# A change to a kernel

A Trainium2 kernel in raw Bass. Each change is traced through the code before it is run; then its result is given, and at the end why.

## The inputs

From the reference program:

~~~python
D_MODEL = 1024
BATCH = 1
SEQ = 512
DEPTH = 2
GRID_W = 64
CTX_LEN = 256
MIX_W = D_MODEL
DA_HEAD_DIM = 64
DA_W = MIX_W // 2
DA_HEADS = DA_W // (2 * DA_HEAD_DIM)
FN_W = MIX_W - DA_W
FN_GROUPS = 4
FN_GW = FN_W // FN_GROUPS
Q_BLOCK = 128
ROPE_THETA = 10000.0
ROPE_AXIS_DIM = DA_HEAD_DIM // 2
HY_FILTER_EMB = 33
HY_FILTER_HIDDEN = 64
HY_DECAY_TARGET = 1e-2
HY_FAST_DECAY = 0.3
HY_SLOW_DECAY = 1.5
FFN_HIDDEN = ((8 * D_MODEL // 3 + 127) // 128) * 128
N_MOD = 6
LN_EPS = 1e-5
F32 = jnp.float32
N_MIXERS = 2
N_HEADS = 8
HEAD_DIM = D_MODEL // N_HEADS
CHUNK = 64
N_GROUPS = 4
EXPERTS_PER_GROUP = 8
N_EXPERTS = N_GROUPS * EXPERTS_PER_GROUP
TOP_K = 2
D_EXPERT = D_MODEL // 2
MOE_BLOCK = 128
EPS = 1e-6
_drawn_inputs = setup_inputs
def setup_inputs(seed=0):
    out = dict(first_inputs(seed))
    for name, value in second_inputs(seed + 1).items():
        if name != "x":
            out[name + "_2"] = value
    return out
def setup_inputs(seed=0):
    import zlib
    import numpy as np
    out = dict(_drawn_inputs(seed))
    spreads = {}
    factors = {'ffn_conv_b': 3.782,
     'da_lam_q2': 2.94,
     'da_subln_g': 8.0,
     'hy_conv_b': 3.182,
     'hy_f_b1': 3.11,
     'hy_f_freq': 4.501,
     'ctx_2': 3.297,
     'c_ctx_2': 4.459,
     'onorm_a_2': 3.862}
    for name, (base, spread) in spreads.items():
        noise = np.random.default_rng([zlib.crc32(name.encode()), seed]).standard_normal(out[name].shape)
        drawn = base * np.exp(spread * noise) if base else spread * noise
        out[name] = jnp.asarray(drawn.astype(out[name].dtype))
    for name, factor in factors.items():
        out[name] = (out[name] * factor).astype(out[name].dtype)
    return out
~~~

## The kernel

This version passes the check below. Parts that the changes do not touch are left out, as marked.

~~~python
import math
from contextlib import ExitStack
import numpy as np
import concourse.bass as bass
from concourse import mybir
F32 = mybir.dt.float32
F32R = mybir.dt.float32r
I32 = mybir.dt.int32
U32 = mybir.dt.uint32
ALU = mybir.AluOpType
ACT = mybir.ActivationFunctionType
AX = mybir.AxisListType
ds = bass.ds
P = 128
D = 1024
KD = D // P
T = 512
# ... lines 18 to 21 left out
ALPHA = (2 * DEPTH) ** 0.25
# ... lines 23 to 25 left out
NT = T // P
NTC = TC // P
NTA = NT + NTC
KEYS = TC + T
SLOTS = 4
SLOT = KD * 512
EXPERTS, GROUPS, PER_GROUP = 32, 4, 8
BLOCKS = 2 * T // P + EXPERTS
# ... lines 34 to 111 left out
class Core:
    def __init__(self, nc, d, stack):
# ... lines 114 to 119 left out
        self.ps = stack.enter_context(nc.psum_tensor("psum", [P, 8, 512], F32))
        self.kept = {}
        self.stage_end = self.sem("stage_end")
# ... lines 123 to 130 left out
    def shared(self, name, n):
        if name not in self.kept:
            self.kept[name] = [self.sem(name), 0]
        s, base = self.kept[name]
        self.kept[name][1] += n
        return s, base
# ... lines 137 to 142 left out
    def view(self, at, *dims):
        n = int(np.prod(dims))
        v = self.columns(at, n)
        if len(dims) == 1:
            return v
        names = "abcde"[:len(dims)]
        return v.rearrange(f"p ({' '.join(names)}) -> p {' '.join(names)}", **dict(zip(names[:-1], dims[:-1])))
# ... lines 150 to 155 left out
    def const(self, name):
        a, n = _CONST_COLS[name]
        return self.columns(CONST0 + a, n)
# ... lines 159 to 179 left out
    def load_slab(self, sp, n):
        if n >= SLOTS:
            sp.wait_ge(self.slab_out[n % SLOTS], n // SLOTS)
# ... lines 183 to 202 left out
    def __init__(self, core):
        self.c = core
    def tensor(self, pe): pass
    def scalar(self, act): pass
# ... lines 207 to 209 left out
class Load(Stage):
    def __init__(self, core):
        super().__init__(core)
        self.loaded, _ = core.shared("loaded", 64)
    def scalar(self, act):
        c, d = self.c, self.c.d
        act.dma_start(c.view(CONST0, NCONST), d["const"]).then_inc(self.loaded, 16)
        act.dma_start(c.view(PAR0, NPAR), d["vectors"]).then_inc(self.loaded, 16)
        act.wait_ge(self.loaded, 32)
        act.dma_start(c.x, d["x_t"].rearrange("(k p) t -> p k t", p=P)).then_inc(self.loaded, 16)
        act.dma_start(c.hc, d["ctx_t"].rearrange("(k p) t -> p k t", p=P)).then_inc(self.loaded, 16)
        a, _ = PAR["c"]
        v = c.view(PAR0 + a, 32)
        act.activation(v, v, ACT.Silu)
class Loaded(Stage):
    def scalar(self, act):
        act.wait_ge(self.c.shared("loaded", 0)[0], 64)
class LoadContext(Stage):
    def __init__(self, core):
        super().__init__(core)
        self.loaded, self.base = core.shared("loaded", 16)
    def scalar(self, act):
        act.dma_start(self.c.hc, self.c.d["ctx2_t"].rearrange("(k p) t -> p k t", p=P)).then_inc(self.loaded, 16)
        act.wait_ge(self.loaded, self.base + 16)
class Modulation(Stage):
    def __init__(self, core, layer, w, bias, cond, cond_ctx, acc=None, slabs=(0, 12)):
        super().__init__(core)
        self.layer, self.bias, self.w = layer, bias, w
        self.acc = W0 if acc is None else acc
        self.first, self.slabs = slabs[0], slabs[1] - slabs[0]
        self.jobs = [[(cond, 4 * s)] + ([(cond_ctx, 48 + 4 * s)] if cond_ctx and s < 4 else []) for s in range(*slabs)]
        self.n = []
        if acc is None:
            for s in range(self.slabs):
                self.add_slab()
        self.summed, self.base = core.shared("mod_summed", self.before(self.slabs))
        self.turned, _ = core.shared("mod_turned", self.before(self.slabs))
# ... lines 247 to 249 left out
    def before(self, s):
        return sum(len(x) for x in self.jobs[:s])
    def vector_slab(self, dve, s):
# ... lines 253 to 257 left out
        for i, (cond, _) in enumerate(self.jobs[s]):
            if q + i >= 4:
                dve.wait_ge(self.turned, self.base + q + i - 3)
# ... lines 261 to 271 left out
    def tensor_slab(self, pe, s):
        c = self.c
        q = self.before(s)
        for i, (_, col) in enumerate(self.jobs[s]):
# ... lines 276 to 279 left out
            ins.then_inc(self.turned, 1)
    def finish(self, dve):
        c = self.c
        dve.wait_ge(self.turned, self.base + self.before(self.slabs))
# ... lines 284 to 302 left out
    def __init__(self, core, layer, gain, what):
        super().__init__(core)
        self.args = layer, gain, what
# ... lines 306 to 309 left out
class Norm(Stage):
    def __init__(self, core, src, dst, tokens, centre, scale, shift, scratch=None, after=None):
        super().__init__(core)
        self.scratch = W0 if scratch is None else scratch
        self.src, self.dst, self.t, self.centre = src, dst, tokens, centre
        self.scale, self.shift = scale, shift
        self.after, self.next = after, None
# ... lines 317 to 324 left out
        self.tiles, self.tiles0 = core.shared("x_tile", KD)
# ... lines 326 to 330 left out
    def wait_tile(self, eng, k):
        if self.after:
            eng.wait_ge(self.tiles, self.after.tiles0 + k + 1)
# ... lines 334 to 340 left out
        ins = pe.matmul(self.c.ps[:, 0, 0:self.t], self.c.const("one_over_d"), self.src[:, k, :],
                        start=(k == 0), stop=(k == KD - 1))
# ... lines 343 to 346 left out
        ins = pe.matmul(self.c.ps[:, self.bank, 0:self.t], self.c.const("one_over_d"),
                        self.c.view(self.scratch + 512 * k, self.t), start=(k == 0), stop=(k == KD - 1))
# ... lines 349 to 381 left out
    def square(self, act, k):
# ... lines 383 to 385 left out
        act.activation(self.c.view(self.scratch + 512 * k, self.t), src[:, k, :], ACT.Square).then_inc(self.act, 1)
    def scalar(self, act):
# ... lines 388 to 399 left out
        for k in range(KD):
# ... lines 401 to 406 left out
            ins.then_inc(self.tiles, 1)
            if self.next:
                act.wait_ge(self.tiles, self.tiles0 + k + 1)
                self.next.parts.lift(act, self.part(k))
    leads = False
# ... lines 412 to 418 left out
        ins = pe.matmul(out, c.rounded(w), c.rounded(x), start=(start and i == 0), stop=(stop and i == 2))
    return ins
class Parts:
    def __init__(self, core, src, src_high, count, units):
        self.c = core
        self.src = [(v[:, k, :], h[:, k, :]) for v, h in zip(src, src_high) for k in range(KD)]
        self.units = units
        self.raised, self.raised0 = core.shared("parts_raised", len(self.src))
        self.cut, self.cut0 = core.shared("parts_cut", len(self.src) + 1)
        self.made, self.made0 = core.shared("parts_high", count)
        self.low, self.low0 = core.shared("parts_low", count - 1)
# ... lines 430 to 477 left out
    return [core.view(at + KD * P * u, KD, P) for u in range(n)]
class Project(Stage):
# ... lines 480 to 486 stand in the diff
        self.parts = Parts(core, [src], [core.view(room, KD, T)], KD, unit_ring(core, room + KD * T, UNITS))
    def unit(self, m):
        return self.c.slot(self.n[m // 4], KD, 512)[:, :, P * (m % 4):P * (m % 4) + P]
    def tensor(self, pe):
        c = self.c
        for m in range(KD):
# ... lines 493 to 495 left out
            if m >= self.norm.behind:
                self.norm.early(pe, m - self.norm.behind)
        for m in range(KD - self.norm.behind, KD):
# ... lines 499 to 504 stand in the diff
            self.parts.lift(act, k)
        self.parts.make_high(act, 2, self.unit(2), None, 0)
        for m in range(UNITS, KD):
            if m == 4:
                c.arrived(act, self.n[1])
            self.parts.make_high(act, m, self.unit(m), self.full, self.base + m - UNITS + 1)
            if not self.norm.centre and m > UNITS:
                self.norm.square(act, m - UNITS - 1)
    def vector(self, dve):
# ... lines 514 to 522 left out
        for m in range(KD):
# ... lines 524 to 526 left out
            dve.scalar_tensor_tensor(out=c.x[:, m, :], in0=c.ps[:, m, :], scalar=self.gate(m),
                                     in1=c.x[:, m, :], op0=ALU.mult, op1=ALU.add).then_inc(self.tiles, 1)
# ... lines 529 to 555 left out
        self.tiles = [("q", m) for m in range(4)] + [("k", m) for m in range(4)] + [("kc", m) for m in range(4)]
        self.tiles += [("f", m) for m in range(4)] + [("v", t) for t in range(NTA)]
        self.full, self.base = core.shared("tile_full", len(self.tiles))
# ... lines 559 to 618 left out
    def scalar(self, act):
        c = self.c
        act.dma_start(c.view(A_ROPE, 2 * T), c.d["rope"]).then_inc(self.table, 16)
        lam_in = c.shared("att_lam_in", 64)[0]
        for i, n in enumerate(("da_lam_q1", "da_lam_k1", "da_lam_q2", "da_lam_k2")):
            act.dma_start(c.view(A_SMALL, 4)[0:64, i:i + 1], c.d[n].rearrange("a (p b) -> (a p) b", b=1)).then_inc(lam_in, 16)
        for u in range(2, 16):
            if u in (4, 8, 12):
                c.arrived(act, self.n["qkfv"[u // 4]])
            if u >= 4:
                act.wait_ge(self.full, self.base + (u - 4 if u < 8 else u) + 1)
            high(c, act, self.unit_high(u), self.unit(u)).then_inc(self.parts.made, 1)
# ... lines 631 to 664 left out
class Attention(Stage):
# ... lines 666 to 707 left out
    def exponentials(self, act, i):
        act.wait_ge(self.negmax, i + 1)
        if i >= 2:
            act.wait_ge(self.turned, i - 1)
# ... lines 712 to 733 left out
    def tensor(self, pe):
# ... lines 735 to 743 left out
        for i in range(self.TILES):
# ... lines 745 to 753 left out
            ins.then_inc(self.turned, 1)
# ... lines 755 to 761 left out
    def scalar(self, act):
# ... lines 763 to 769 left out
        for i in range(self.TILES):
# ... lines 771 to 773 left out
            act.wait_ge(self.turned, i + 1)
# ... lines 775 to 779 left out
            act.activation(self.raw[:, i, :], c.ps[:, 7, 256:256 + P], ACT.Copy).then_inc(self.kept, 1)
# ... lines 781 to 808 left out
    def turn(self, pe):
        for h in range(HEADS):
# ... lines 811 to 813 left out
            ins.then_inc(self.turned, 1)
    def finish(self, dve):
        for h in range(HEADS):
            dve.wait_ge(self.turned, self.TILES + h + 1)
            dve.tensor_scalar(self.c.view(A_MIX + T * h, T), self.c.ps[:, h, :], self.gain, None, ALU.mult)
class FourierMix(Stage):
    def __init__(self, core, attention):
        super().__init__(core)
        self.attention = attention
        self.full, self.free, self.done = (core.sem("fm_" + n) for n in ("full", "free", "done"))
        self.cs, self.l = attention.cs, attention.l
        self.ab = core.view(A_K, NT, 4, 256)
# ... lines 826 to 881 left out
        self.tiles = [(s, q) for s in range(NF // 2) for q in range(4)]
# ... lines 883 to 959 left out
class FfnOut(Stage):
    def __init__(self, core, i, gate):
        super().__init__(core)
        self.gate, self.leads = gate, False
        self.tiles, self.tiles0 = core.shared("x_tile", KD)
        w = core.d["ffn_w_out"][i]
        self.n = [core.slab(row_slab(w, 512 * s, min(512 * s + 512, FFN))) for s in range(6)]
        self.full, self.base = core.shared("tile_full", KD)
        self.cut, self.cut0 = core.shared("parts_cut", NF)
        self.low, self.low0 = core.shared("parts_low", NF)
        self.made, self.made0 = core.shared("parts_high", NF)
        self.free, self.free0 = core.shared("parts_free", NF - 1)
        self.raised, self.raised0 = core.shared("parts_raised", NF)
# ... lines 973 to 995 left out
    def scalar(self, act):
        c = self.c
        for kt in range(NF):
            if kt % 4 == 0:
                c.arrived(act, self.n[kt // 4])
            if kt >= UNITS:
                act.wait_ge(self.free, self.free0 + kt - UNITS + 1)
            high(c, act, self.row_high(kt), self.row(kt)).then_inc(self.made, 1)
            high(c, act, self.src_high(kt), self.src(kt)).then_inc(self.raised, 1)
    def vector(self, dve):
# ... lines 1006 to 1013 left out
        for m in range(KD):
            dve.wait_ge(self.full, self.base + m + 1)
            dve.scalar_tensor_tensor(out=c.x[:, m, :], in0=c.ps[:, m, :], scalar=self.gate(m),
                                     in1=c.x[:, m, :], op0=ALU.mult, op1=ALU.add).then_inc(self.tiles, 1)
Y_K = W0
Y_TAB = Y_K + 2 * NT * D
Y_HF = Y_TAB + 2 * NT * T
# ... lines 1021 to 1049 left out
        core.hy_norm = core.view(ADA0 + 256 - 16, KD)
# ... lines 1051 to 1200 left out
    def scalar(self, act):
        c = self.c
        for j, m in enumerate(self.order):
            act.wait_ge(self.full, self.full0 + j + 1)
            if j + 2 < 24:
                if (j + 2) % 4 == 0:
                    c.arrived(act, self.n[(j + 2) // 4])
                self.parts.make_high(act, j + 2, self.unit(j + 2), None, 0)
            if 10 <= j < 16:
                act.wait_ge(self.conv, self.conv0 + j - 1)
            act.activation(self.dst(j), c.ps[:, j % 7, :], ACT.Identity, scale=c.par("hy_conv_w1", m),
                           bias=c.par("hy_conv_b", m)).then_inc(self.centre, 1)
# ... lines 1213 to 1229 left out
class HyenaConv(Stage):
    def __init__(self, core):
        super().__init__(core)
        (self.table, self.turned, self.turned_out, self.spec, self.prod, self.y, self.y_out) = (
            core.sem("hyc_" + n) for n in ("table", "turned", "turned_out", "spec", "prod", "y", "y_out"))
        self.v, self.x0 = core.view(Y_HB, KD, T), core.view(Y_HF, KD, T)
        self.vt = core.view(Y_VT, NT, D)
        self.tab = core.view(Y_TAB, 2, NT, T)
        self.k = core.view(Y_K, 2, NT, D)
        core.mix = self.x0
    def scalar(self, act):
        act.dma_start(self.tab, self.c.d["hy_fwd"].rearrange("p (a k n) -> p a k n", a=2, k=NT)).then_inc(self.table, 16)
        act.wait_ge(self.prod, 8)
        act.dma_start(self.tab, self.c.d["hy_back"].rearrange("p (a k n) -> p a k n", a=2, k=NT)).then_inc(self.table, 16)
    def tensor(self, pe):
        c = self.c
        for i in range(8):
            t, half = i // 2, i % 2
            if i >= 4:
                pe.wait_ge(self.turned_out, i - 3)
# ... lines 1250 to 1252 left out
            ins.then_inc(self.turned, 1)
        pe.wait_ge(self.turned_out, 8)
# ... lines 1255 to 1273 left out
    def vector(self, dve):
        c = self.c
        for i in range(8):
            t, half = i // 2, i % 2
            dve.wait_ge(self.turned, i + 1)
            dve.tensor_copy(self.vt[:, t, 512 * half:512 * half + 512], c.ps[:, i % 4, :]).then_inc(self.turned_out, 1)
# ... lines 1280 to 1306 left out
B_END = B_Y + KD * T
class ShortConv(Stage):
    def __init__(self, core):
        super().__init__(core)
        w = core.d["w_in_b_2"][0]
        self.order = [m for part in (1, 2, 0) for m in range(8 * part, 8 * part + 8)]
        self.n = [core.slab(k_slab(w, P * self.order[4 * s], P * self.order[4 * s] + 512)) for s in range(6)]
        self.full, self.full0 = core.shared("tile_full", 24)
        self.free, self.free0 = core.shared("tile_used", 24)
        self.parts = Parts(core, [core.h], [core.view(B_END, KD, T)], 24, unit_ring(core, B_END + KD * T, UNITS))
# ... lines 1317 to 1336 left out
    def scalar(self, act):
        c = self.c
        self.parts.make_high(act, 2, self.unit(2), None, 0)
        for j in range(UNITS, 24):
            if j % 4 == 0:
                c.arrived(act, self.n[j // 4])
            self.parts.make_high(act, j, self.unit(j), self.full, self.full0 + j - UNITS + 1)
# ... lines 1344 to 1400 left out
class DeltaGates(Stage):
    def __init__(self, core):
        super().__init__(core)
        self.n = core.slab(k_slab(core.d["w_in_a_2"][0], 4 * D, 4 * D + 32))
        (self.rows, self.full, self.sigmoid, self.shifted, self.soft, self.gate, self.summed) = (
            core.sem("gate_" + n) for n in ("rows", "full", "sigmoid", "shifted", "soft", "gate", "summed"))
        v = core.view
        self.g, self.beta, self.gcum = v(G_G, NTA, 16), v(G_BETA, NTA, 16), v(G_GC, NTA, 16)
        self.t1, self.t2 = v(G_T1, NTA, 16), v(G_T2, NTA, 16)
        self.alog, self.dt = v(G_ROW, 16), v(G_ROW + 16, 16)
    def tensor(self, pe):
# ... lines 1412 to 1422 left out
        pe.matmul(c.ps[:, 2, 0:96], c.const("cum_b"), c.view(G_G, 96), start=True, stop=True).then_inc(self.summed, 1)
# ... lines 1424 to 1457 left out
class DeltaHeads(Stage):
# ... lines 1459 to 1478 left out
        core.mix = v(G_MIX, KD, T)
        self.before = len(core.slabs)
# ... lines 1481 to 1501 left out
    def pool_head(self, pool, h):
# ... lines 1503 to 1514 left out
        def mask(l):
            m = self.c.view(G_MASK + P * (7 * l + 1), P).unsqueeze(1).to_broadcast([P, NTA, P])
            self.wait(pool, h, "tt", l + 1)
            pool.sem_inc(self.settled, 1)
# ... lines 1519 to 1521 left out
        pool.sem_inc(self.settled, 1)
# ... lines 1523 to 1529 left out
        self.wait(pool, h, "turned_out", 2)
        pool.sem_inc(self.settled, 1)
# ... lines 1532 to 1553 left out
    def sync(self, sp):
# ... lines 1555 to 1557 left out
        if self.before >= SLOTS:
            sp.wait_ge(c.slab_out[slot], self.before // SLOTS)
# ... lines 1560 to 1564 left out
        with sp.Fori(0, DHEADS - 1) as h:
            self.wait(sp, h, "full", 6)
            load(h + 1)
        self.wait(sp, DHEADS - 1, "full", 6)
# ... lines 1569 to 1590 left out
    def scalar(self, act):
        for part in range(4):
            self.weight_high(act, 0, part)
        for x_high, x, _ in self.src.values():
            for k in range(KD):
                high(self.c, act, x_high[:, k, :], x[:, k, :]).then_inc(self.raised, 1)
        for i in range(6):
            self.evacuate(act, 0, i)
        self.squares(act, 0)
        self.roots(act, 0, 6, slice(0, NTA + NT))
        self.keep_keys(act, 0)
        with act.Fori(0, DHEADS - 1) as h:
            self.scalar_head(act, h, True)
        self.scalar_head(act, DHEADS - 1, False)
    def project(self, pe, h, i, ks):
# ... lines 1606 to 1620 left out
    def lengths(self, pe, h, squares, roots):
        c, ident = self.c, self.c.const("ident")
# ... lines 1623 to 1630 left out
        self.wait(pe, h, "turned_out", 1)
# ... lines 1632 to 1635 left out
    def turn_values(self, pe, h):
# ... lines 1637 to 1640 left out
        ins.then_inc(self.s["turned"], 1)
    def turn_keys(self, pe, h):
# ... lines 1643 to 1645 left out
        ins.then_inc(self.s["turned"], 1)
    def keep_values(self, dve, h):
        self.wait(dve, h, "turned", 1)
        dve.tensor_copy(self.vt.rearrange("p t n -> p (t n)"), self.c.pair(4, KEYS)).then_inc(self.s["turned_out"], 1)
    def keep_keys(self, act, h):
        self.wait(act, h, "turned", 2)
        act.activation(self.kt.rearrange("p t n -> p (t n)"), self.c.pair(6, KEYS), ACT.Copy).then_inc(self.s["turned_out"], 1)
# ... lines 1653 to 1680 left out
    def roots(self, act, sums, bank, cols):
        act.wait_ge(self.s["sumsq"], sums + 1)
# ... lines 1683 to 1688 left out
    def unit(self, dve, sums, std):
        c = self.c
        self.invert(dve, std, slice(0, NTA + NT))
        dve.wait_ge(self.s["sumsq"], sums + 2)
# ... lines 1693 to 1695 left out
    def tensor_head(self, pe, h, more):
        c, s = self.c, self.s
        ident = c.const("ident")
# ... lines 1699 to 1711 left out
        self.wait(pe, h, "turned_out", 2)
# ... lines 1713 to 1724 left out
        def place(l):
            self.wait(pe, h, "tt", l + 1)
# ... lines 1727 to 1740 left out
        def update(v, l):
            TT, A = self.lane(l, L_TT, NTA, P), self.lane(l, L_A, NTA, P)
            self.wait(pe, h, "a_out", 2 * l + 1 if v == 1 else 4 * v - 3 + l)
            for t in range(NTA):
# ... lines 1745 to 1747 left out
                ins = pe.matmul(c.pair(4 * l + 2, KEYS)[:, cols], A[:, t, :], TT[:, t, :], start=False, stop=True,
                                skip_group_check=True)
# ... lines 1750 to 1806 left out
        for t in range(NT):
            ins = pe.matmul(c.ps[:, 2, P * t:P * t + P], self.root[:, NTA + NT + t:NTA + NT + t + 1].to_broadcast([P, P]),
                            ident, start=True, stop=True)
# ... lines 1810 to 1817 left out
    def scalar_head(self, act, h, more):
# ... lines 1819 to 1835 left out
        def keep_masked(v, l):
            self.wait(act, h, "a", 2 * v - 1 + l)
            act.activation(self.lane(l, L_A, KEYS), c.pair(4 * l, KEYS), ACT.Copy).then_inc(s["a_out"], 1)
        def keep_update(v, l):
# ... lines 1840 to 1843 left out
            act.activation(self.lane(l, L_TT, KEYS), c.pair(4 * l + 2, KEYS), ACT.Copy).then_inc(s["a_out"], 1)
# ... lines 1845 to 1854 left out
        for i in range(2 * NTA):
            l = i % 2
            self.wait(act, h, "vn", i + 1)
            act.activation(self.st(l, 2), c.ps[:, 2 * l, P:2 * P], ACT.Copy).then_inc(s["vn_out"], 1)
# ... lines 1859 to 1865 left out
        act.activation(self.o, c.ps[:, 1, :], ACT.Copy).then_inc(s["vn_out"], 1)
# ... lines 1867 to 1874 left out
    def vector_head(self, dve, h, more):
# ... lines 1876 to 1888 left out
        ident = c.const("ident").unsqueeze(1).to_broadcast([P, NTA, P])
# ... lines 1890 to 1899 left out
        def first(l):
# ... lines 1901 to 1907 left out
            dve.drain().then_inc(s["tt"], 1)
# ... lines 1909 to 1974 left out
        dve.scalar_tensor_tensor(out=c.view(G_MIX, KD * T)[:, ds(h * T, T)], in0=self.o, scalar=c.par("onorm_a"),
                                 in1=self.z_now, op0=ALU.mult, op1=ALU.mult)
# ... lines 1977 to 1984 stand in the diff
M_IDX = M_KEEP + 112
M_GI = M_KEEP + 200
M_SLOT = W0
M_HI = M_SLOT + 2 * SLOT
M_S = M_HI + 2 * SLOT
# ... lines 1990 to 1992 left out
M_G = HC0
M_GT = H0
# ... lines 1995 to 2015 stand in the diff
            a = at[0]
            at[0] += int(np.prod(dims))
            return v(a, *dims)
        self.new = new
        self.lg = new(NT, 36)
# ... lines 2021 to 2040 stand in the diff
        act.wait_ge(self.placed, self.base["placed"] + 16 * 8)
        act.dma_start(c.view(M_IDX, BLOCKS + 2, 2).bitcast(I32), c.d["table"].rearrange("(b p) c -> p b c", p=P))\
            .then_inc(self.back, 16)
        act.wait_ge(self.back, self.base["back"] + 16)
    def gpsimd(self, pool):
        c = self.c
        for k in range(2):
# ... lines 2048 to 2053 stand in the diff
        pool.drain().then_inc(self.vals_done, 1)
        pool.wait_ge(self.vals_done, self.base["vals_done"] + 1)
        pool.dma_start(c.d["table"].rearrange("(p b) c -> p (b c)", p=P), self.padv).then_inc(self.filled, 16)
        pool.wait_ge(self.filled, self.base["filled"] + 16)
        pool.wait_ge(self.dest_done, self.base["dest_done"] + 1)
        for k in range(2):
            for t in range(NT):
                pool.indirect_dma_start(c.d["table"], bass.IndirectOffsetOnAxis(ap=self.dest[:, k, t:t + 1], axis=0),
                                        self.vals[:, k, t, :], None).then_inc(self.placed, 16)
        pool.wait_ge(self.placed, self.base["placed"] + 16 * 8)
# ... lines 2064 to 2073 stand in the diff
            if i >= 4:
                pe.wait_ge(self.turned_out, self.base["turned_out"] + i - 3)
            for m in range(4):
# ... lines 2077 to 2088 stand in the diff
        iota = c.const("iota")
        def row(v, n, m):
            return v.unsqueeze(1).to_broadcast([P, n, m])
        def col(v, m):
            return v.unsqueeze(2).to_broadcast([P, v.shape[1], m])
        def tt(out, a, b, op):
            dve.tensor_tensor(out, a, b, op)
            dve.drain()
# ... lines 2097 to 2105 left out
        def first_max(e, n):
            top, idx, hot = new(NT), new(NT), new(NT, n)
            reduce(top, e, ALU.max)
            tt(hot, e, col(top, n), ALU.is_ge)
            ts(hot, hot, -100.0, 100.0, ALU.mult, ALU.add)
            tt(hot, hot, row(iota[:, 0:n], NT, n), ALU.add)
            reduce(idx, hot, ALU.min)
# ... lines 2113 to 2126 stand in the diff
        dve.reciprocal(sg, sg)
        dve.drain()
        tt(group_w, top, sg, ALU.mult)
        pick, le, m8 = new(NT, GROUPS, PER_GROUP), new(NT, PER_GROUP), new(NT)
        for t in range(NT):
            dve.tensor_tensor(pick[:, t], self.lg[:, t, GROUPS:36].rearrange("p (g e) -> p g e", g=GROUPS),
# ... lines 2133 to 2142 left out
        tt(self.e8, self.e8, h1, ALU.add)
        e2, i2, h2 = first_max(self.e8, PER_GROUP)
        den = new(NT)
        tt(den, e1, e2, ALU.add)
        dve.reciprocal(den, den)
        dve.drain()
        tt(den, den, group_w, ALU.mult)
        wt = c.view(M_WT, NT, 2)
        tt(wt[:, :, 0], den, e1, ALU.mult)
        tt(wt[:, :, 1], den, e2, ALU.mult)
        for k, idx in enumerate((i1, i2)):
            eid = new(NT)
            dve.scalar_tensor_tensor(out=eid, in0=gi, scalar=float(PER_GROUP), in1=idx, op0=ALU.mult, op1=ALU.add)
# ... lines 2156 to 2166 stand in the diff
            ts(part, cnt, float(P * b), None, ALU.is_gt)
            tt(nb, nb, part, ALU.add)
        dve.tensor_tensor_scan(ends, c.const("ones")[:, 0:EXPERTS], nb, 0.0, ALU.mult, ALU.add)
        dve.drain()
        tt(part, ends, nb, ALU.subtract)
        ts(part, part, float(P), None, ALU.mult)
        tt(base, base, row(part, NT, EXPERTS), ALU.add)
        for k in range(2):
            tt(self.hot[:, k], self.hot[:, k], base, ALU.mult)
# ... lines 2176 to 2183 stand in the diff
        even = new(BLOCKS // 2)
        ts(even, iota[:, 0:BLOCKS:2], ends[:, EXPERTS - 1:EXPERTS], None, ALU.is_lt)
# ... lines 2186 to 2197 stand in the diff
        self.scatter = [core.shared(f"expert_scatter{b}", 0)[0] for b in range(2)]
        (self.clear, self.turned, self.gt_high, self.gt, self.silu, self.prod, self.hturned, self.ht_high, self.ht,
         self.y_out, self.gidx, self.sidx, self.settled, self.made, self.low, self.multiplied) = (
            core.shared("expert_" + n, 0)[0] for n in ("clear", "turned", "gt_high", "gt", "silu", "prod",
                "hturned", "ht_high", "ht", "y_out", "gidx", "sidx", "settled", "made", "low", "multiplied"))
        v = core.view
        self.g, self.y_sb = v(M_G, 2, D), v(M_Y, 2, D)
        self.gt_hi, self.gt_lo = v(M_GT, KD, P), v(M_GT + D, KD, P)
        self.s_sb, self.hh = v(M_S, 512), v(M_HH, 512)
        self.ht_hi, self.ht_lo = v(M_HT, 4, P), v(M_HT + 512, 4, P)
        self.plan = v(M_PLAN + 48 * i, BLOCKS + 1).bitcast(I32)
        self.plan_first = v(M_PLAN, BLOCKS + 1).bitcast(I32)
        self.idx = v(M_IDX, BLOCKS + 2, 2).bitcast(I32)
# ... lines 2211 to 2214 left out
    def steps(self, eng):
        more = eng.value_load(self.plan[0:1, BLOCKS:BLOCKS + 1], min_val=3, max_val=BLOCKS // 2 - 1)
        if self.i == 0:
            return 0, more
        first = eng.value_load(self.plan_first[0:1, BLOCKS:BLOCKS + 1], min_val=3, max_val=BLOCKS // 2 - 1)
# ... lines 2220 to 2222 left out
    def unit_high(self, o, u):
        at = (6 * (o + self.i) + u) % self.DEEP
        return self.c.view(M_HI + SLOT // 2 * at, SLOT // 2)
# ... lines 2226 to 2228 left out
    def wait_units(self, eng, i, o, u):
        eng.wait_ge(self.multiplied, self.units(i, o, u, self.ROOM))
# ... lines 2231 to 2237 stand in the diff
            s = 3 * (o % 2) + j
            if not fresh:
                self.wait_units(sp, i, o - 2 + j // 2, (1, 3, 5)[j])
            if after:
                sp.wait_ge(after, 16 * i + 16)
# ... lines 2243 to 2248 stand in the diff
        load(0, first, 0, 2, True)
        load(0, first, 2, 0)
        load(0, first, 2, 1)
        load(0, first, 1, 2, True)
        with sp.Fori(0, more - 1) as step:
# ... lines 2254 to 2265 left out
    def settle(self, pool):
        pool.sem_inc(self.settled, 1)
# ... lines 2268 to 2275 left out
    def scatter_rows(self, pool, b):
        pool.indirect_dma_start(self.c.d["pair_rows"],
                                bass.IndirectOffsetOnAxis(ap=self.si[:, b:b + 1].bitcast(U32), axis=0),
                                self.y_sb[:, b, :], None,
                                bounds_check=2 * T - 1, oob_is_err=False).then_inc(self.scatter[b], 16)
    def scatter_block(self, pool, step, i, o):
# ... lines 2282 to 2288 left out
        self.scatter_rows(pool, b)
    def gpsimd(self, pool):
        if self.i == 0:
            pool.memset(self.si, PAD)
# ... lines 2293 to 2301 stand in the diff
            self.settle(pool)
# ... lines 2303 to 2308 stand in the diff
        with pool.Fori(0, more - 1) as step:
            i = first + step
# ... lines 2311 to 2320 left out
    def tensor(self, pe):
        c = self.c
        ident = c.const("ident")
        first, more = self.steps(pe)
        if self.i == 0:
            for s in (self.silu, self.prod, self.hturned, self.y_out):
                pe.sem_inc(s, 1)
            pe.sem_inc(self.multiplied, self.ROOM)
        def turn(i, o):
            b = o % 2
            pe.wait_ge(self.gather[b], 16 * i + (16 * (o // 2) + 16))
            for half in range(2):
# ... lines 2333 to 2335 left out
                ins.then_inc(self.turned, 1)
# ... lines 2337 to 2350 left out
        def result(i, o):
            pe.wait_ge(self.ht, 2 * i + o)
# ... lines 2353 to 2389 left out
    def scalar(self, act):
        c = self.c
        first, more = self.steps(act)
        def make_high(i, o, u):
# ... lines 2394 to 2398 left out
            act.activation(c.rounded(self.unit_high(o, u)), self.unit_raw(o, u), ACT.Copy).then_inc(self.made, 1)
# ... lines 2400 to 2403 left out
        def gt(i, o):
            for half in range(2):
                act.wait_ge(self.turned, 4 * i + (2 * o + half + 1))
                act.activation(c.rounded(self.gt_hi[:, 4 * half:4 * half + 4, :].rearrange("p k n -> p (k n)")),
                               c.ps[:, half, :], ACT.Copy).then_inc(self.gt_high, 1)
        def ht(i, o):
            act.wait_ge(self.hturned, 2 * i + (o + 2))
            act.activation(c.rounded(self.ht_hi.rearrange("p k n -> p (k n)")), c.ps[:, 4, :], ACT.Copy).then_inc(self.ht_high, 1)
        def result(i, o):
            self.wait_units(act, i, o, 5)
            self.wait_sent(act, i, o - 1)
            act.activation(self.y_sb[:, (o - 1) % 2, 512:D], c.ps[:, 6, :], ACT.Copy).then_inc(self.y_out, 1)
# ... lines 2416 to 2451 left out
    def vector(self, dve):
# ... lines 2453 to 2467 left out
        def ht(i, o):
            dve.wait_ge(self.ht_high, 2 * i + (o + 1))
            hi, lo = (v.rearrange("p k n -> p (k n)") for v in (self.ht_hi, self.ht_lo))
            dve.tensor_tensor(c.rounded(lo), c.ps[:, 4, :], c.rounded(hi), ALU.subtract).then_inc(self.ht, 1)
# ... lines 2472 to 2511 left out
class Combine(Stage):
    def __init__(self, core, i, gate):
        super().__init__(core)
        self.i, self.gate, self.leads = i, gate, False
        self.tiles, self.tiles0 = core.shared("x_tile", KD)
        self.rows, self.rows0 = core.shared("combine_rows", 16 * NT)
        self.sum, self.sum0 = core.shared("combine_sum", NT)
        self.turned, self.turned0 = core.shared("combine_turned", KD)
        self.y = core.view(W0, NT, 2, D)
    def scalar(self, act):
        rows = self.c.d["pair_rows"].rearrange("(k t p) n -> p t k n", k=2, t=NT)
        for t in range(NT):
            act.dma_start(self.y[:, t], rows[:, t]).then_inc(self.rows, 16)
    def vector(self, dve):
# ... lines 2526 to 2533 left out
        for m in range(KD):
            dve.wait_ge(self.turned, self.turned0 + m + 1)
            dve.scalar_tensor_tensor(out=c.x[:, m, :], in0=c.ps[:, m, :], scalar=self.gate(m), in1=c.x[:, m, :],
                                     op0=ALU.mult, op1=ALU.add).then_inc(self.tiles, 1)
    def tensor(self, pe):
        c = self.c
        pe.wait_ge(self.sum, self.sum0 + NT)
        for m in range(KD):
            for t in range(NT):
                ins = pe.transpose(c.ps[:, m, P * t:P * t + P], self.y[:, t, 0, P * m:P * m + P], c.const("ident"))
            ins.then_inc(self.turned, 1)
class Store(Stage):
    def __init__(self, core):
        super().__init__(core)
        self.stored, self.base = core.shared("loaded", 16)
    def scalar(self, act):
        act.dma_start(self.c.d["out"].rearrange("(k p) t -> p k t", p=P), self.c.h).then_inc(self.stored, 16)
        act.wait_ge(self.stored, self.base + 16)
def stages(core):
    c, d = core, core.d
    out = []
    def add(s, joined=False):
        s.joined, s.index = joined, len(out)
        s.number = sum(not q.joined for q in out)
        out.append(s)
        return s
    def g(layer, what):
        return lambda m: c.ada(layer, what, m)
# ... lines 2562 to 2564 left out
    for i in range(2):
# ... lines 2566 to 2570 left out
        before = add(Norm(c, c.x, c.h, T, True, g(i, 1), g(i, 0), scratch=Y_HF if i else W0), joined=True)
# ... lines 2572 to 2583 left out
        project = add(Project(c, w, mix, g(i, 2), ALPHA, room=W0), joined=True)
        norm = project.norm = add(Norm(c, c.x, c.x, T, True, p(f"ln1_g{i}"), p(f"ln1_b{i}"), after=project), joined=True)
        norm = add(Norm(c, c.x, c.h, T, True, g(i, 4), g(i, 3), after=norm), joined=True)
# ... lines 2587 to 2594 left out
    for i in range(2):
        l = 2 + i
        if i == 0:
            add(Gains(c, l, f"norm_mix{i}", 1), joined=True)
            add(Gains(c, l, f"norm_ffn{i}", 4), joined=True)
            add(Gains(c, l, "norm_mix0", 7), joined=True)
            add(LoadContext(c))
            add(Norm(c, c.hc, c.hc, TC, False, g(l, 7), g(l, 6)), joined=True)
            add(Norm(c, c.x, c.h, T, False, g(l, 1), g(l, 0)))
# ... lines 2604 to 2606 left out
        else:
            add(Gains(c, l, f"norm_mix{i}", 1), joined=True)
            add(Gains(c, l, f"norm_ffn{i}", 4), joined=True)
            norm = add(Norm(c, c.x, c.h, T, False, g(l, 1), g(l, 0), scratch=B_END + 7 * D, after=combine), joined=True)
            mixer = add(ShortConv(c))
            norm.follow(mixer, True)
# ... lines 2613 to 2621 stand in the diff
    add(Norm(c, c.x, c.h, T, False, p("final_norm"), None, scratch=B_END + 7 * D, after=combine))
    add(Store(c))
    return out
def build(nc, d):
    with ExitStack() as stack:
        core = Core(nc, d, stack)
        plan = stages(core)
        block = stack.enter_context(nc.Block())
        def meet(eng, s):
            if not s.joined:
                eng.drain().then_inc(core.stage_end, 1)
                eng.wait_ge(core.stage_end, 4 * (s.number + 1))
        @block.sync
        def _(sp):
            n = 0
            for s in plan:
# ... lines 2638 to 2642 left out
                if isinstance(s, Experts):
# ... lines 2644 to 2647 left out
                    sp.wait_ge(core.stage_end, 4 * (s.number + 1))
                    combine = plan[s.index + 1]
                    sp.wait_ge(combine.rows, combine.rows0 + 16 * NT)
# ... lines 2651 to 2719 left out
~~~

## The check

Each version is built for the chip and then run in the instruction-level simulator with its race detector on. The run must end, and the outputs must be finite and agree with the reference within bounds. A version can fail by a data race, a semaphore race, a deadlock, NaN or inf, wrong values, a read of memory that it has not written, or a refusal by the build. The simulator fills memory that was never written with NaN and refuses most reads of bytes that still belong to an earlier tile.

## Change 1, to the kernel above

~~~diff
--- before.py
+++ after.py
@@ -480,7 +480,7 @@
     def __init__(self, core, w, src, gate, keep, room):
         super().__init__(core)
         self.gate, self.keep = gate, keep
-        self.norm, self.leads = None, True
+        self.norm, self.leads, self.route = None, True, None
         self.tiles, self.tiles0 = core.shared("x_tile", KD)
         self.n = [core.slab(k_slab(w, 512 * s, 512 * s + 512)) for s in range(2)]
         self.full, self.base = core.shared("tile_full", KD)
@@ -499,6 +499,8 @@
             self.norm.early(pe, m)
     def scalar(self, act):
         c = self.c
+        if self.route:
+            self.route.fetch(act)
         c.arrived(act, self.n[0])
         self.parts.open_high(act, self.unit(0), self.unit(1))
         for k in range(KD):
@@ -1977,8 +1979,8 @@
         self.end(dve, h)
 R_HT = W0
 R_W = R_HT + NT * D
-R_SM = R_W + KD * 36
-R_END = R_SM + 3600
+R_SM = R_W
+R_END = R_SM + 4000
 M_KEEP = W0 + WORK - 256
 M_WT = M_KEEP
 M_PLAN = M_KEEP + 8
@@ -1995,21 +1997,21 @@
 PAD = 1 << 20
 TABLE = (BLOCKS + 2) * P
 class Route(Stage):
-    def __init__(self, core, i):
+    def __init__(self, core, i, norm):
         super().__init__(core)
-        self.i = i
-        self.per = {"w": 32, "turned": 8, "turned_out": 8, "stored": 16, "logits": 1, "gsub": 1, "gexp": 1,
+        self.i, self.norm = i, norm
+        self.per = {"w": 32, "turned": 8, "turned_out": 8, "stored": 16, "logits": 2, "rowed": 1, "gsub": 1, "gexp": 1,
                     "esub": 1, "eexp": 1, "rank": 1, "filled": 16, "placed": 128, "back": 16,
-                    "hot_done": 1, "dest_done": 1, "vals_done": 1}
+                    "hot_done": 1, "dest_done": 1, "vals_done": 1, "planned": 1}
         self.base = {}
         for n, k in self.per.items():
             self.base[n] = core.shared("route_" + n, k)[1]
         (self.w, self.turned, self.turned_out, self.stored, self.logits, self.gsub, self.gexp, self.esub,
          self.eexp, self.rank, self.filled, self.placed, self.back, self.hot_done, self.dest_done,
-         self.vals_done) = (
+         self.vals_done, self.rowed, self.planned) = (
             core.shared("route_" + n, 0)[0] for n in ("w", "turned", "turned_out", "stored", "logits",
                 "gsub", "gexp", "esub", "eexp", "rank", "filled", "placed", "back", "hot_done",
-                "dest_done", "vals_done"))
+                "dest_done", "vals_done", "rowed", "planned"))
         v = core.view
         at = [R_SM]
         def new(*dims):
@@ -2021,20 +2023,32 @@
         self.eg, self.e8 = new(NT, GROUPS), new(NT, PER_GROUP)
         self.hot = new(2, NT, EXPERTS)
         self.both = new(NT, EXPERTS)
+        self.sums = new(NT + 1, EXPERTS)
         self.destf = new(2, NT)
         self.dest = new(2, NT).bitcast(U32)
         self.vals = new(2, NT, 2).bitcast(I32)
         self.padv = new(2 * (BLOCKS + 2)).bitcast(I32)
         self.ht = v(R_HT, NT, D)
-        self.rw = v(R_W, KD, 36)
-    def scalar(self, act):
-        c, d = self.c, self.c.d
+        self.rw = v(M_G, KD, 36)
+        self.lg_rows = v(M_HI, T)
+    def fetch(self, act):
+        d = self.c.d
         act.dma_start(self.rw[:, :, 0:GROUPS], d["router_g_2"][self.i].rearrange("(k p) n -> p k n", p=P)).then_inc(self.w, 16)
         act.dma_start(self.rw[:, :, GROUPS:36], d["router_e_2"][self.i].rearrange("(k p) n -> p k n", p=P)).then_inc(self.w, 16)
+    def keep_rows(self, act, i):
+        act.wait_ge(self.turned, self.base["turned"] + i + 1)
+        act.activation(self.ht[:, i // 2, 512 * (i % 2):512 * (i % 2) + 512], self.c.ps[:, i % 4, :], ACT.Copy)\
+            .then_inc(self.turned_out, 1)
+    def scalar(self, act):
+        c = self.c
         act.wait_ge(self.gsub, self.base["gsub"] + 1)
         act.activation(self.eg, self.eg, ACT.Exp).then_inc(self.gexp, 1)
+        for i in range(4):
+            self.keep_rows(act, i)
         act.wait_ge(self.esub, self.base["esub"] + 1)
         act.activation(self.e8, self.e8, ACT.Exp).then_inc(self.eexp, 1)
+        for i in range(4, 8):
+            self.keep_rows(act, i)
         act.wait_ge(self.turned_out, self.base["turned_out"] + 8)
         act.dma_start(c.d["h_rows"].rearrange("(t p) n -> p t n", p=P), self.ht).then_inc(self.stored, 16)
         act.wait_ge(self.stored, self.base["stored"] + 16)
@@ -2048,6 +2062,8 @@
             for j in range(2):
                 pool.iota(self.vals[:, k, :, j], [[P, NT]], base=T * k * j, channel_multiplier=1)
         pool.memset(self.padv, PAD)
+        pool.wait_ge(self.logits, self.base["logits"] + 1)
+        pool.sem_inc(c.shared("expert_settled", 0)[0], 1)
         pool.memset(c.view(M_G, 2, D), 0.0)
         if self.i == 0:
             pool.memset(c.view(M_Y, 2, D), 0.0)
@@ -2064,10 +2080,14 @@
     def tensor(self, pe):
         c = self.c
         pe.wait_ge(self.w, self.base["w"] + 32)
+        for k in range(KD):
+            pe.wait_ge(self.norm.tiles, self.norm.tiles0 + k + 1)
+            ins = pe.matmul(c.ps[0:36, 6, :], self.rw[:, k, :], c.h[:, k, :], start=(k == 0), stop=(k == KD - 1))
+        ins.then_inc(self.logits, 1)
+        pe.wait_ge(self.rowed, self.base["rowed"] + 1)
         for t in range(NT):
-            for k in range(KD):
-                ins = pe.matmul(c.ps[:, 6, 36 * t:36 * t + 36], c.h[:, k, P * t:P * t + P], self.rw[:, k, :],
-                                start=(k == 0), stop=(k == KD - 1))
+            ins = pe.transpose(c.ps[:, 7, 36 * t:36 * t + 36], self.lg_rows[0:36, P * t:P * t + P],
+                               c.const("ident")[0:36, 0:36])
         ins.then_inc(self.logits, 1)
         for i in range(8):
             t, half = i // 2, i % 2
@@ -2077,12 +2097,10 @@
                 ins = pe.transpose(c.ps[:, i % 4, P * m:P * m + P], c.h[:, 4 * half + m, P * t:P * t + P], c.const("ident"))
             ins.then_inc(self.turned, 1)
         pe.wait_ge(self.hot_done, self.base["hot_done"] + 1)
-        for t in range(NT):
-            for b in range(t + 1):
-                pe.matmul(c.ps[:, 7, 32 * t:32 * t + 32], c.const("before" if b == t else "ones"), self.both[:, b, :],
-                          start=(b == 0), stop=(b == t))
-        for t in range(NT):
-            ins = pe.matmul(c.ps[:, 7, 128:160], c.const("ones"), self.both[:, t, :], start=(t == 0), stop=(t == NT - 1))
+        pe.matmul(c.ps[:, 5, 0:32 * (NT + 1)], c.const("ones"), self.sums.rearrange("p t e -> p (t e)"),
+                  start=True, stop=False, skip_group_check=True)
+        ins = pe.matmul(c.ps[:, 5, 0:32 * NT], c.const("before"), self.both.rearrange("p t e -> p (t e)"),
+                        start=False, stop=True, skip_group_check=True)
         ins.then_inc(self.rank, 1)
     def vector(self, dve):
         c, new = self.c, self.new
@@ -2113,14 +2131,14 @@
             tt(hot, row(iota[:, 0:n], NT, n), col(idx, n), ALU.is_equal)
             return top, idx, hot
         dve.wait_ge(self.logits, self.base["logits"] + 1)
-        dve.tensor_copy(self.lg, c.ps[:, 6, 0:36 * NT].rearrange("p (t n) -> p t n", t=NT))
+        dve.tensor_copy(self.lg_rows[0:36, :], c.ps[0:36, 6, :]).then_inc(self.rowed, 1)
+        dve.memset(self.sums[:, 0, :], 0.0)
+        dve.wait_ge(self.logits, self.base["logits"] + 2)
+        dve.tensor_copy(self.lg, c.ps[:, 7, 0:36 * NT].rearrange("p (t n) -> p t n", t=NT))
         dve.drain()
         mg, sg, group_w = new(NT), new(NT), new(NT)
         reduce(mg, self.lg[:, :, 0:GROUPS], ALU.max)
         dve.tensor_tensor(self.eg, self.lg[:, :, 0:GROUPS], col(mg, GROUPS), ALU.subtract).then_inc(self.gsub, 1)
-        for i in range(8):
-            dve.wait_ge(self.turned, self.base["turned"] + i + 1)
-            dve.tensor_copy(self.ht[:, i // 2, 512 * (i % 2):512 * (i % 2) + 512], c.ps[:, i % 4, :]).then_inc(self.turned_out, 1)
         dve.wait_ge(self.gexp, self.base["gexp"] + 1)
         reduce(sg, self.eg, ALU.add)
         top, gi, ghot = first_max(self.eg, GROUPS)
@@ -2156,11 +2174,13 @@
             dve.drain()
             tt(self.hot[:, k], row(iota[:, 0:EXPERTS], NT, EXPERTS), col(eid, EXPERTS), ALU.is_equal)
         tt(self.both, self.hot[:, 0], self.hot[:, 1], ALU.add)
+        for t in range(NT):
+            tt(self.sums[:, t + 1, :], self.sums[:, t, :], self.both[:, t, :], ALU.add)
         dve.drain().then_inc(self.hot_done, 1)
         dve.wait_ge(self.rank, self.base["rank"] + 1)
         cnt, nb, part, ends, base = new(EXPERTS), new(EXPERTS), new(EXPERTS), new(EXPERTS), new(NT, EXPERTS)
-        dve.tensor_copy(cnt, c.ps[:, 7, 128:160])
-        dve.tensor_copy(base, c.ps[:, 7, 0:128].rearrange("p (t e) -> p t e", t=NT))
+        dve.tensor_copy(cnt, c.ps[:, 5, 128:160])
+        dve.tensor_copy(base, c.ps[:, 5, 0:128].rearrange("p (t e) -> p t e", t=NT))
         dve.drain()
         ts(nb, cnt, 0.0, None, ALU.is_gt)
         for b in range(1, NT):
@@ -2176,8 +2196,7 @@
             reduce(self.destf[:, k, :], self.hot[:, k], ALU.add)
         dve.tensor_copy(self.dest, self.destf)
         dve.drain().then_inc(self.dest_done, 1)
-        planf, cmp = new(48), c.view(R_HT, BLOCKS, EXPERTS)
-        dve.wait_ge(self.stored, self.base["stored"] + 16)
+        planf, cmp = new(48), c.view(M_HI + T, BLOCKS, EXPERTS)
         tt(cmp, row(ends, BLOCKS, EXPERTS), col(iota[:, 0:BLOCKS], EXPERTS), ALU.is_le)
         reduce(planf[:, 0:BLOCKS], cmp, ALU.add)
         ts(planf[:, 0:BLOCKS], planf[:, 0:BLOCKS], float(EXPERTS - 1), None, ALU.min)
@@ -2186,12 +2205,13 @@
         reduce(planf[:, BLOCKS:BLOCKS + 1], even, ALU.add)
         ts(planf[:, BLOCKS:BLOCKS + 1], planf[:, BLOCKS:BLOCKS + 1], -1.0, None, ALU.add)
         dve.tensor_copy(c.view(M_PLAN + 48 * self.i, BLOCKS + 1).bitcast(I32), planf[:, 0:BLOCKS + 1])
+        dve.drain().then_inc(self.planned, 1)
 class Experts(Stage):
     DEEP = 4
     ROOM = 12
-    def __init__(self, core, i, weights):
+    def __init__(self, core, i, weights, route):
         super().__init__(core)
-        self.i = i
+        self.i, self.route = i, route
         self.w1, self.w3, self.w2 = (core.d[w][i] for w in weights)
         self.w_in = [core.shared(f"expert_in{j}", 0)[0] for j in range(6)]
         self.gather = [core.shared(f"expert_gather{b}", 0)[0] for b in range(2)]
@@ -2231,7 +2251,7 @@
     def wait_sent(self, eng, i, o):
         eng.wait_ge(self.scatter[o % 2], 16 * i + (16 * (o // 2) + 16))
     def sync(self, sp):
-        sp.wait_ge(self.c.stage_end, 4 * self.number)
+        sp.wait_ge(self.route.planned, self.route.base["planned"] + 1)
         first, more = self.steps(sp)
         def load(step, i, o, j, fresh=False, after=None):
             e = sp.value_load(self.plan[0:1, ds(2 * step + o, 1)], min_val=0, max_val=EXPERTS - 1)
@@ -2243,6 +2263,7 @@
             src = (self.w1, self.w3, self.w2)[j][ds(e, 1)].rearrange("a (k p) n -> p (a k) n", p=P)
             sp.dma_start(self.slot(s, *((KD, 512) if j < 2 else (4, D))), src).then_inc(self.w_in[s], 16)
         load(0, first, 0, 0, True)
+        sp.wait_ge(self.c.stage_end, 4 * self.number)
         load(0, first, 0, 1, True, self.gather[0])
         load(0, first, 1, 0, True)
         load(0, first, 1, 1, True)
@@ -2293,9 +2314,6 @@
             pool.drain().then_inc(self.clear, 1)
             pool.wait_ge(self.clear, 1)
         first, more = self.steps(pool)
-        if self.i == 0:
-            for b in range(2):
-                self.scatter_rows(pool, b)
         def gather_next(step, i, o):
             pool.wait_ge(self.gather[o % 2], 16 * i + (16 * (o // 2)))
             pool.wait_ge(self.turned, 4 * i + (2 * o - 2))
@@ -2303,6 +2321,9 @@
             self.gather_block(pool, step, i, o)
         for b in range(2):
             self.gather_block(pool, 0, first, b)
+        if self.i == 0:
+            for b in range(2):
+                self.scatter_rows(pool, b)
         gather_next(0, first, 2)
         gather_next(0, first, 3)
         self.scatter_block(pool, 0, first, 0)
@@ -2613,9 +2634,10 @@
             mix, w = c.view(B_Y, KD, T), d["w_out_b_2"][0]
         room = B_END if i else W0
         project = add(Project(c, w, mix, g(l, 2), 1.0, room=room), joined=True)
-        project.norm = add(Norm(c, c.x, c.h, T, False, g(l, 4), g(l, 3), scratch=room + 7 * D, after=project))
-        add(Route(c, i))
-        ex = Experts(c, i, ("w1_2", "w3_2", "w2_2"))
+        project.norm = add(Norm(c, c.x, c.h, T, False, g(l, 4), g(l, 3), scratch=room + 7 * D, after=project), joined=True)
+        route = project.route = Route(c, i, project.norm)
+        add(route)
+        ex = Experts(c, i, ("w1_2", "w3_2", "w2_2"), route)
         ex.at = len(c.slabs)
         add(ex)
         combine = add(Combine(c, i, g(l, 5)), joined=True)
~~~

### Trace

1. Hunks in order.
 - Project gets `route`; its `scalar` now starts with `self.route.fetch(act)`.
 - `R_SM` moves from `R_W + 288` to `R_W`, and `R_END = R_SM + 4000`.
 - Route: takes `norm`; semaphores `logits` 2, `rowed`, `planned`; new `sums` [5, 32]; `rw` moved to `M_G`, `lg_rows` at `M_HI`.
 - Route scalar: weight DMAs move to `fetch`; the eight row copies move from DVE to ACT.
 - Route gpsimd: a wait on `logits` and a `sem_inc` before `memset(M_G)`; the iotas and `padv` memset stay ahead of them.
 - Route tensor: logits as [36, 512] in bank 6, four transposes to bank 7, rank in bank 5 with two matmuls.
 - Route vector: `lg_rows` copy, `sums` chain, bank 5 reads, `cmp` at `M_HI + T`, `planned` after a drain.
 - Experts: SP waits `planned`, issues one load, then waits `stage_end`; the two dump scatters follow the first gathers.
 - stages: the Norm between Project and Route becomes `joined=True`.

2. What the joined flag removes. `meet` does `eng.drain().then_inc(core.stage_end, 1)` and `wait_ge(core.stage_end, 4 * (s.number + 1))` only `if not s.joined`. With number k counting earlier unjoined stages, the Experts wait `4 * self.number` is the meeting that ends Route, so the meeting follows its stage. Before, the order was Project, Norm, meeting, Route, meeting. Now it is Project, Norm, Route, meeting. Every first access of Route on each engine that conflicts with one of Project or Norm needs an order of its own against it.

3. Addresses in columns for i = 0. `room = B_END if i else W0` gives W0. D = 1024, KD = 8, T = 512. Project holds `core.view(room, KD, T)` at W0+0..4096 and `unit_ring(core, room + KD * T, UNITS)` from W0+4096; the visible ring expression steps by `KD * P` = 1024, so unit 0 is W0+4096..5120. Norm scratch starts at `room + 7 * D`, its squares at W0+7168..11264, which fits three units. Route: `R_HT` W0+0..4096, `R_SM` W0+4096..8096, `lg_rows` W0+8192..8704, `cmp` W0+8704..9984.

4. ACT, PE and DVE against those ranges. PE first waits `w` and then `self.norm.tiles0 + k + 1` for k = 0..7, so its `logits` increment follows all eight Norm tiles. DVE writes `lg_rows` after `logits` base+1. Are scratch reads over by then? The statistics matmuls precede the route matmuls on PE, and the Trainium skill's TensorE page says MATMULs complete in program order. ACT writes `ht` only after `turned`, which is later still. These three are ordered behind the last use.

5. Pool. `Route.gpsimd` begins:
 `pool.iota(self.vals[:, k, :, j], ...)` four times, then `pool.memset(self.padv, PAD)`, and only then `pool.wait_ge(self.logits, self.base["logits"] + 1)`.
 Where is `vals`? The `new` calls from `R_SM`: lg 144, eg 16, e8 32 (208 with lg not counted twice: 144+16+32 = 192), hot 256, both 128, sums 160, destf 8, dest 8. The running sum is 192+256+128+160+8+8 = 752. So `vals` (16) is W0+4848..4864. `padv` is 2·42 = 84 columns, W0+4864..4948.

6. Does this touch Project's live bytes? Unit 0 is W0+4096..5120 and contains both ranges entirely. A small omitted allocation between them would move them by tens of columns; to leave unit 0 would take 172 more columns before `padv`, and anything up to W0+7168 is still another unit. Even past that, the range would be Norm scratch. No placement inside this part of `R_SM` is free of them.

7. Who uses unit 0 and when? ACT in Project.scalar: `self.parts.open_high(act, self.unit(0), self.unit(1))`, then `make_high` for later m reusing the ring after `self.full`. PE multiplies from the ring. These writes and reads happen on ACT and PE after the mixer. Can Pool be behind them? Pool's printed Route code has no wait ahead of the iotas. The shown methods of Project and Norm have no gpsimd body, and the meeting that held Pool is gone. The body of Pool's block function is omitted, but its printed rule is `meet`, which skips joined stages. At most Pool is held by the meeting that ends the mixer, which precedes Project's ring writes.

8. Concretely at i = 0: Pool leaves the mixer's meeting and writes W0+4848..4948, while ACT waits for a slab and writes all 1024 columns of unit 0, and PE reads them. No semaphore lies between the pairs in either direction. If Pool is early, ACT destroys `vals` and `padv`, later sent to `table` by `pool.dma_start(...)` and the scatters. If Pool is late, the unit's rounded weights are damaged. Both are write-write and write-read conflicts. The detector needs no unlucky schedule, as the two sides are never ordered.

9. Fetch. `rw` at `M_G = HC0`: for i = 0, the DMA from ACT follows the mixer, whose reads of `hc` come first. PE waits `w` 32. The `M_G` memset follows `logits` +1, hence the last read of `rw`. That order closes.

10. `pool.sem_inc(expert_settled)`: could a count be met by the wrong increment? The printed `settle` only increments and no printed line waits on it; the omitted lines decide nothing visible.

11. Rank. Group 1 writes columns 0..160 with `start=True`, group 2 adds 0..128. `sums[:, 0]` is 0, `sums[:, t+1] = sums[:, t] + both[:, t]`, each `tt` drained. Block t gets ones·(sum over b<t) plus before·both[t], and columns 128..160 give the total: the former values. The second matmul meets set written bits and accumulates, as the PSUM page states for a matmul without the first flag.

12. Logits transpose: in [36, 128], identity [36, 36], output [128, 36] at 36t; four give 144 columns in bank 7. `rowed` is waited for first. Legal and ordered.

13. SP. `planned` comes from a DVE drain after the plan write, so `value_load` sees it. The first load's slot lies in omitted lines; whether it meets `ht` at W0 cannot be told.

14. Weighing. Arithmetic, plan and PE order hold. The fault met first is Pool's unguarded iota and `padv` memset inside Project's unit ring at i = 0, present on every schedule because nothing orders them. Wrong table entries would be its consequence, but the detector should report the access pair first. The forecast is a data race in SBUF.

Verdict before the run: it fails with a data race (chance of passing: 7 in 100).

### Result

The version failed with a data race.

~~~text
RaceCondition: Single-core race (core 0)
WRITE(work_rounded) without proper synchronization with prior op WRITE(work) which is Pool instruction #172, but this WRITE is only synchronized with Pool instructions through #171.
Prior Instruction I-19102 :  PL Iota wait:S[stage_end]>=60 out=[dt.int32@work_set+4848:[[24338, 128], [2, 4]]] pattern=[[128, 4]] base=0 channel_multiplier=1 
Current Instruction I-13283 : ACT Activation wait:S[slab_in1]>=496 out=[dt.float32r@work_rounded_set+4096:[[24338, 128], [1, 1024]]] in=[dt.float32@ring_set+4096:[[16384, 128], [512, 8], [1, 128]], 0, 1, 0] func=ActivationFunctionType.Copy  update:S[parts_high]++1
~~~

## Trying a fix

Steps 5 to 8 found it: Pool's `Iota` at `work_set+4848` lies inside ACT's 1024-column write at `work_rounded_set+4096`, and `stage_end>=60` orders neither behind the other. The `logits` wait and its `sem_inc` must stand before the iotas and the `padv` memset, which shares the slip.

~~~diff
--- before.py
+++ after.py
@@ -2059,10 +2059,10 @@
     def gpsimd(self, pool):
         c = self.c
+        pool.wait_ge(self.logits, self.base["logits"] + 1)
+        pool.sem_inc(c.shared("expert_settled", 0)[0], 1)
         for k in range(2):
             for j in range(2):
                 pool.iota(self.vals[:, k, :, j], [[P, NT]], base=T * k * j, channel_multiplier=1)
         pool.memset(self.padv, PAD)
-        pool.wait_ge(self.logits, self.base["logits"] + 1)
-        pool.sem_inc(c.shared("expert_settled", 0)[0], 1)
         pool.memset(c.view(M_G, 2, D), 0.0)
         if self.i == 0:
~~~

The first `logits` increment follows PE's last use of Project's units and of the Norm scratch, so Pool's writes come after both. No semaphore count changes, and PE's increment waits on nothing from Pool, so no cycle arises. The remaining risk is a second fault that this one hid, chiefly the early SP load, whose slot rests on left-out lines. Passing is likely. Chance of passing: 82 in 100.

The patched version passed the check.

The patched version passed, so the race is gone and no second fault showed; it was not run on a chip. Moving the wait cures the fault: the iotas and the `padv` memset now follow the first `logits` increment. They give up their overlap with Project and Norm, which the joined stage had opened; the rest of the change stays. The forecast's doubt about the early SP load rests on left-out lines.

## Why change 1 failed

Accesses by two engines to one place in SBUF, at least one of them a write, need an order between them. The Trainium skill's architecture page calls the engines independent processors and unsynced access to one memory a real hazard, so a chip can be harmed too: `vals` and `padv` are lost if ACT writes the unit after Pool, and the weights are damaged if Pool writes between ACT's write and PE's last read. Before the change, the meeting after the unjoined Norm protected these iotas. PE's `logits` increment, after all eight `x_tile` waits, now replaces it.

The trace in hindsight. The verdict was right, and steps 5 to 8 decided it. Step 5 is false in "208 with lg not counted twice": 144 + 16 + 32 is 192, the value its running sum of 752 uses. Step 6 is false in "to leave unit 0 would take 172 more columns before `padv`": 5120 − 4948 = 172 only brings its end to the edge; moving its start out takes 256, and 272 for `vals`. The conclusion holds. Step 8 is too strong in "If Pool is late, the unit's rounded weights are damaged": a write by Pool after PE's last read of the unit harms no weight. Step 7 leaned on Pool's omitted block function, which the message settles through the `stage_end` wait. Steps 9, 10 and 13 rested partly on left-out lines. The slot doubt of step 13 stands in the patched version too, and that version passed in the simulator.

To carry over. When a stage is joined to its predecessor and the meeting between them goes, list for each engine the instructions ahead of its first wait that orders it behind the earlier stage's last use, and compare their columns with the earlier stage's live buffers. A wait placed before one memset does not cover the writes in front of it.
